# A change to a kernel

A Trainium2 kernel in Tile for eight cores. Each change is traced through the code before it is run; then its result is given, and at the end why.

## The inputs

From the reference program:

~~~python
D_MODEL = 1024
BATCH = 1
SEQ = 256
DEPTH = 1
CONV_DIM = 512
CONV_WIDTH = 31
CONV_GROUPS = 8
N_HEADS = 8
HEAD_DIM = 64
ATTN_DIM = N_HEADS * HEAD_DIM
Q_BLOCK = 128
N_EXPERTS = 64
TOP_K = 8
N_GROUPS = 8
TOPK_GROUPS = 4
EXPERT_DIM = 256
SHARED_DIM = 256
ROUTED_SCALE = 2.5
TOKEN_CHUNK_MAX = 1024
EPS = 1e-6
OFF_CONV = 0
OFF_Q = OFF_CONV + 2 * CONV_DIM
OFF_K = OFF_Q + ATTN_DIM
OFF_V = OFF_K + ATTN_DIM
OFF_F = OFF_V + ATTN_DIM
OFF_GC = OFF_F + N_HEADS
OFF_GA = OFF_GC + D_MODEL
IN_COLS = OFF_GA + D_MODEL
kernel_name = "hybrid_conformer_fox_moe_block"
_drawn_inputs = setup_float32
def setup_float32(seed: int = 0) -> dict:
    key = jax.random.key(0)
    ks = jax.random.split(key, 24)
    L, D = DEPTH, D_MODEL
    f32 = jnp.float32
    def nrm(k, shape, scale):
        return jax.random.normal(k, shape, f32) * scale
    return {
        "x": nrm(ks[0], (BATCH, SEQ, D), 1.0),
        "c": nrm(ks[1], (BATCH, D), 1.0),
        "w_ada": nrm(ks[2], (L, D, 6 * D), 0.1 * D ** -0.5),
        "b_ada": nrm(ks[3], (L, 6 * D), 0.02),
        "norm1_g": 1.0 + nrm(ks[4], (L, D), 0.02),
        "w_in": nrm(ks[5], (L, D, IN_COLS), D ** -0.5),
        "w_dw": nrm(ks[6], (L, CONV_WIDTH, CONV_DIM), CONV_WIDTH ** -0.5),
        "b_dw": nrm(ks[7], (L, CONV_DIM), 0.02),
        "conv_gn_g": 1.0 + nrm(ks[8], (L, CONV_DIM), 0.02),
        "conv_gn_b": nrm(ks[9], (L, CONV_DIM), 0.02),
        "w_conv_out": nrm(ks[10], (L, CONV_DIM, D), CONV_DIM ** -0.5),
        "q_norm_g": 1.0 + nrm(ks[11], (L, HEAD_DIM), 0.02),
        "k_norm_g": 1.0 + nrm(ks[12], (L, HEAD_DIM), 0.02),
        "b_forget": 2.0 + nrm(ks[13], (L, N_HEADS), 0.1),
        "w_attn_out": nrm(ks[14], (L, ATTN_DIM, D), ATTN_DIM ** -0.5),
        "w_out": nrm(ks[15], (L, D, D), D ** -0.5),
        "norm2_g": 1.0 + nrm(ks[16], (L, D), 0.02),
        "w_router": nrm(ks[17], (L, D, N_EXPERTS), D ** -0.5),
        "router_bias": nrm(ks[18], (L, N_EXPERTS), 0.01),
        "w_experts_gate_up": nrm(ks[19], (L, N_EXPERTS, D, 2 * EXPERT_DIM), D ** -0.5),
        "w_experts_down": nrm(ks[20], (L, N_EXPERTS, EXPERT_DIM, D), EXPERT_DIM ** -0.5),
        "w_shared_gate_up": nrm(ks[21], (L, D, 2 * SHARED_DIM), D ** -0.5),
        "w_shared_down": nrm(ks[22], (L, SHARED_DIM, D), SHARED_DIM ** -0.5),
    }
def setup_float32(seed=0):
    import zlib
    import numpy as np
    out = dict(_drawn_inputs(seed))
    spreads = {}
    factors = {'b_ada': 3.036,
     'norm1_g': 8.0,
     'w_dw': 2.863,
     'b_dw': 8.0,
     'conv_gn_g': 8.0,
     'conv_gn_b': 8.0,
     'q_norm_g': 8.0,
     'k_norm_g': 8.0,
     'b_forget': 8.0,
     'w_attn_out': 3.801,
     'norm2_g': 8.0,
     'router_bias': 6.606}
    for name, (base, spread) in spreads.items():
        noise = np.random.default_rng([zlib.crc32(name.encode()), seed]).standard_normal(out[name].shape)
        drawn = base * np.exp(spread * noise) if base else spread * noise
        out[name] = __import__('jax').numpy.asarray(drawn.astype(out[name].dtype))
    for name, factor in factors.items():
        out[name] = (out[name] * factor).astype(out[name].dtype)
    return out
def setup_inputs():
    return {k: jnp.asarray(v).astype(jnp.bfloat16) for k, v in setup_float32(0).items()}
~~~

## The kernel

This version passes the check below.

~~~python
from concourse import bass, mybir
FP = mybir.dt.float32
BF = mybir.dt.bfloat16
AF = mybir.ActivationFunctionType
OP = mybir.AluOpType
AX = mybir.AxisListType
D = 1024
T = 256
KT = 8
OFF_Q, OFF_K, OFF_V, OFF_F, OFF_GC, OFF_GA = 1024, 1536, 2048, 2560, 2568, 3592
GROUPS = [list(range(8))]
EPS = 1e-6
def input_shard_spec():
    ax = ("core_a", "core_b", "hbm")
    return {
        "w_ada": (None, None, ax),
        "w_experts_gate_up": (None, ax, None, None),
        "w_experts_down": (None, ax, None, None),
    }
def kernel(tc, ins, outs):
    nc = tc.nc
    V, S, G, PE, SY = nc.vector, nc.scalar, nc.gpsimd, nc.tensor, nc.sync
    out = outs[0]
    pid = nc.partition_id()
    from contextlib import ExitStack
    with ExitStack() as st:
        cst = st.enter_context(tc.sbuf_pool(name="cst", bufs=1))
        wts = st.enter_context(tc.sbuf_pool(name="wts", bufs=1))
        r1 = st.enter_context(tc.sbuf_pool(name="r1", bufs=1))
        r2 = st.enter_context(tc.sbuf_pool(name="r2", bufs=1))
        r3 = st.enter_context(tc.sbuf_pool(name="r3", bufs=1))
        xch = st.enter_context(tc.sbuf_pool(name="xch", bufs=1))
        S.preload_act_table_set("natural_log_exp_and_others")
        vec = cst.tile([72, 128], BF, name="vec")
        xin = r1.tile([128, 2, D], BF, name="xin", offset=21536)
        SY.dma_start(out=xin[:], in_=ins["x"][0].rearrange("(t p) d -> p t d", p=128))
        wada = r1.tile([128, KT, 768], BF, name="wada", offset=0)
        adav = ins["w_ada"][0].rearrange("(k p) c -> p k c", p=128)
        for i in range(4):
            SY.dma_start(out=wada[:, 2 * i : 2 * i + 2, :], in_=adav[:, 2 * i : 2 * i + 2, :])
        S.dma_start(out=vec[64:72, :], in_=ins["c"][0, :].rearrange("(r p) -> r p", p=128))
        S.dma_start(out=vec[0:48, :], in_=ins["b_ada"][0].rearrange("(r p) -> r p", p=128))
        S.dma_start(out=vec[48:56, :], in_=ins["norm1_g"][0].rearrange("(r p) -> r p", p=128))
        S.dma_start(out=vec[56:64, :], in_=ins["norm2_g"][0].rearrange("(r p) -> r p", p=128))
        dw = cst.tile([31, 2, 64], BF, name="dw")
        bdw = cst.tile([1, 64], BF, name="bdw")
        gnv = cst.tile([128, 2], BF, name="gnv")
        qkg = cst.tile([64, 2], BF, name="qkg")
        bfg = cst.tile([128, 1], BF, name="bfg")
        for j in range(2):
            S.dma_start(out=dw[:, j, :], in_=ins["w_dw"][0][:, bass.ds(pid * 64, 64)])
        xown = cst.tile([32, D], BF, name="xown")
        S.dma_start(out=xown[:], in_=ins["x"][0, bass.ds(pid * 32, 32), :])
        win = r1.tile([128, KT, 577], BF, name="win", offset=12288)
        winv = ins["w_in"][0].rearrange("(k p) c -> p k c", p=128)
        sections = []
        pos = 0
        for off, n in ((OFF_Q, 64), (OFF_K, 64), (OFF_V, 64), (OFF_F, 1), (0, 64), (512, 64), (OFF_GC, 128), (OFF_GA, 128)):
            sections.append((pos, off, n))
            pos += n
        def load_win(i):
            pos, off, n = sections[i]
            SY.dma_start(out=win[:, :, pos : pos + n], in_=winv[:, :, bass.ds(pid * n + off, n)])
        for i in range(4):
            load_win(i)
        modl = xch.tile([128, 6], FP, name="modl")
        moda = xch.tile([128, 8, 6], FP, name="moda")
        gc_s, ga_s = [xch.tile([128, 8, 32], FP, name=f"g{i}_s") for i in "ca"]
        gc_r, ga_r = [xch.tile([128, 8, 32], FP, name=f"g{i}_r") for i in "ca"]
        u_s = xch.tile([128, 8, 64], BF, name="u_s")
        u_r = xch.tile([128, 8, 64], BF, name="u_r")
        o_s = xch.tile([128, 8, 64], BF, name="o_s")
        o_r = xch.tile([128, 8, 64], BF, name="o_r")
        h_s = xch.tile([128, 256], BF, name="h_s")
        h_r = xch.tile([128, 8, 256], BF, name="h_r")
        cw_s = xch.tile([64, 32], BF, name="cw_s")
        cw_r = xch.tile([8, 8, 32], BF, name="cw_r")
        parts = ((0, 4), (4, 6), (6, 8))
        y_r = [xch.tile([128, 8, 32 * (b - a)], BF, name=f"y_r{i}") for i, (a, b) in enumerate(parts)]
        f_s = [xch.tile([32, 128 * (b - a)], BF, name=f"f_s{i}") for i, (a, b) in enumerate(parts)]
        f_all = xch.tile([128, 8, 256], BF, name="f_all")
        f_r = [f_all[16 * a : 16 * b] for a, b in parts]
        cc = st.enter_context(
            tc.collective(
                replica_groups=GROUPS,
                shared_outs=[moda[:], gc_r[:], ga_r[:], u_r[:], o_r[:], h_r[:], cw_r[:], *[a[:] for a in y_r + [f_all]]],
                sems=13,
            )
        )
        def send(i, dst, src, **kw):
            inc = cc.remote_dma_broadcast_einops(dst, src, remote_sem=cc.sems[i], **kw)
            cc.wait_inc(cc.sems[i], inc, acquire=[dst])
        def rsqrt(dst, src, scale, n, pool):
            p = src.shape[0]
            ln = pool.tile([p, n], FP, name="ln", bufs=2)
            S.activation(ln[:], src, AF.Ln, bias=eps[:p], scale=scale)
            S.activation(dst, ln[:], AF.Exp, scale=-0.5)
        w1 = st.enter_context(tc.sbuf_pool(name="w1", bufs=1))
        p1 = st.enter_context(tc.psum_pool(name="p1", bufs=1))
        def ps(shape, dt=FP):
            return p1.tile(shape, dt, name="ps", bufs=8)
        idf = cst.tile([128, 128], FP, name="idf")
        G.memset(idf[:], 0.0)
        G.affine_select(out=idf[:], in_=idf[:], compare_op=OP.not_equal, fill=1.0, base=0, pattern=[[-1, 128]], channel_multiplier=1)
        idb = cst.tile([128, 128], BF, name="idb")
        V.tensor_copy(idb[:], idf[:])
        onf = cst.tile([128, 128], FP, name="onf")
        G.memset(onf[:], 1.0)
        onb = cst.tile([2, 128], BF, name="onb")
        G.memset(onb[:], 1.0)
        eps = cst.tile([128, 1], FP, name="eps")
        G.memset(eps[:], EPS)
        ntri = cst.tile([128, 256], BF, name="ntri")
        G.memset(ntri[:], -1.0)
        G.affine_select(out=ntri[:], in_=ntri[:], compare_op=OP.is_ge, fill=0.0, base=0, pattern=[[1, 256]], channel_multiplier=-1)
        msk = cst.tile([128, 128], BF, name="msk")
        G.memset(msk[:], 0.0)
        G.affine_select(out=msk[:], in_=msk[:], compare_op=OP.is_ge, fill=-1e30, base=0, pattern=[[-1, 128]], channel_multiplier=1)
        us = cst.tile([128, 286], BF, name="us")
        G.memset(us[:, 0:30], 0.0)
        st.enter_context(tc.manual_schedule())
        zz = cst.tile([128, 512], BF, name="zz")
        G.memset(zz[:], 0.0)
        def warm(n):
            w_ = ps([128, 512])
            for _ in range(n):
                PE.matmul(w_[:], lhsT=zz[:, 0:128], rhs=zz[:], start=True, stop=True)
        def gate(ap):
            G.memset(ap, 0.0)
        ssx = w1.tile([128, 2], FP, name="ssx")
        xnT = r2.tile([128, KT, T], FP, name="xnT", offset=0)
        sqx = r2.tile([128, 2, D], FP, name="sqx", offset=8192)
        xT = [ps([128, 4, T], BF) for _ in range(2)]
        for k in range(KT):
            for t in range(2):
                PE.transpose(xT[k // 4][:, k % 4, t * 128 : (t + 1) * 128], xin[:, t, k * 128 : (k + 1) * 128], idb[:])
        S.activation(sqx[:, 0, :], xin[:, 0, :], AF.Square, accum_out=ssx[:, 0:1])
        V.scalar_tensor_tensor(out=sqx[:, 1, :], in0=xin[:, 1, :], scalar=1.0, in1=xin[:, 1, :], op0=OP.mult, op1=OP.mult, accum_out=ssx[:, 1:2])
        rsx = w1.tile([128, 2], FP, name="rsx")
        rsqrt(rsx[:], ssx[:], 1.0 / D, 2, w1)
        rsxb = w1.tile([128, 2, 128], FP, name="eg")
        V.tensor_copy(rsxb[:], rsx[:].unsqueeze(2).to_broadcast([128, 2, 128]))
        vps = ps([128, 72], BF)
        PE.transpose(vps[:], vec[:], idb[:72, :72])
        vT = cst.tile([128, 72], FP, name="vT")
        V.tensor_copy(vT[:], vps[:])
        rbp = ps([128, T])
        for t in range(2):
            PE.matmul(rbp[:, t * 128 : (t + 1) * 128], lhsT=rsxb[:, t, :], rhs=idf[:], start=True, stop=True)
        rbs = w1.tile([128, T], FP, name="u32")
        ec = w1.tile([128, 8], FP, name="ec")
        S.activation(ec[:], vT[:, 64:72], AF.Exp, scale=-1.0)
        S.copy(rbs[:], rbp[:])
        V.tensor_scalar(out=ec[:], in0=ec[:], scalar1=1.0, scalar2=None, op0=OP.add)
        V.reciprocal(ec[:], ec[:])
        sc = w1.tile([128, 8], FP, name="sc")
        V.tensor_tensor(out=sc[:], in0=vT[:, 64:72], in1=ec[:], op=OP.mult)
        schl = w1.tile([128, 8, 2], BF, name="schl")
        V.tensor_copy(schl[:, :, 0], sc[:])
        V.tensor_tensor(out=schl[:, :, 1], in0=sc[:], in1=schl[:, :, 0], op=OP.subtract)
        wtp = ps([128, 31], BF)
        PE.transpose(wtp[:], dw[:].rearrange("p a b -> p (a b)"), idb[:31, :31])
        xo_ps = ps([128, KT, 32], BF)
        for k in range(KT):
            PE.transpose(xo_ps[:, k, :], xown[:, k * 128 : (k + 1) * 128], idb[:32, :32])
        mps = ps([128, 6, 2])
        for k in range(KT):
            for i in range(6):
                PE.matmul(mps[:, i, :], lhsT=wada[:, k, i * 128 : (i + 1) * 128], rhs=schl[:, k, :], start=(k == 0 and i == 0), stop=(k == KT - 1), skip_group_check=True)
        warm(8)
        V.tensor_reduce(out=modl[:], in_=mps[:], axis=AX.X, op=OP.add)
        inc = cc.remote_dma_broadcast_einops(moda[:], modl[:], remote_sem=cc.sems[0], repeat="R p f -> S p R f")
        gate(win[0:1, 0, 193:194])
        cc.wait_inc(cc.sems[0], inc, acquire=[moda[:]])
        for i in range(4, 8):
            load_win(i)
        SY.dma_start(out=bfg[:], in_=ins["b_forget"][0:1, bass.ds(pid, 1)].partition_broadcast(128))
        SY.dma_start(out=qkg[:, 0:1], in_=ins["q_norm_g"][0, :].unsqueeze(1))
        SY.dma_start(out=qkg[:, 1:2], in_=ins["k_norm_g"][0, :].unsqueeze(1))
        SY.dma_start(out=bdw[:], in_=ins["b_dw"][:, bass.ds(pid * 64, 64)])
        wc = r3.tile([128, 4, D], BF, name="wc", offset=0)
        SY.dma_start(out=wc[:], in_=ins["w_conv_out"][0].rearrange("(r p) n -> p r n", p=128))
        for h in range(2):
            SY.dma_start(out=gnv[h * 64 : h * 64 + 64, 0:1], in_=ins["conv_gn_g"][0, bass.ds(pid * 64, 64)].unsqueeze(1))
            SY.dma_start(out=gnv[h * 64 : h * 64 + 64, 1:2], in_=ins["conv_gn_b"][0, bass.ds(pid * 64, 64)].unsqueeze(1))
        wa = r3.tile([128, 4, D], BF, name="wa", offset=8192)
        SY.dma_start(out=wa[:], in_=ins["w_attn_out"][0].rearrange("(r p) n -> p r n", p=128))
        wo = r3.tile([128, KT, D], BF, name="wo", offset=16384)
        for i in range(2):
            SY.dma_start(out=wo[:, 4 * i : 4 * i + 4], in_=ins["w_out"][0].rearrange("(k p) n -> p k n", p=128)[:, 4 * i : 4 * i + 4])
        wr = cst.tile([128, KT, 64], BF, name="wr")
        SY.dma_start(out=wr[:], in_=ins["w_router"][0].rearrange("(k p) n -> p k n", p=128))
        rb = cst.tile([32, 64], BF, name="rb")
        SY.dma_start(out=rb[:], in_=ins["router_bias"][0:1, :].partition_broadcast(32))
        wsg = wts.tile([128, KT, 512], BF, name="wsg")
        wsgv = ins["w_shared_gate_up"][0].rearrange("(k p) n -> p k n", p=128)
        wsd = wts.tile([128, 2, D], BF, name="wsd")
        wg, wd = [None] * 8, [None] * 8
        late_g = {5: (r2, 0), 6: (r1, 0), 7: (r1, 8192)}
        late_d = {4: (r2, 12288), 5: (r2, 8192), 6: (r1, 16384), 7: (r1, 20480)}
        def load_expert(e, which, gated=False):
            late = (late_g, late_d)[which]
            shape = ([128, KT, 512], [128, 2, D])[which]
            nm = f"w{'gd'[which]}{e}"
            if e in late:
                a = late[e][0].tile(shape, BF, name=nm, offset=late[e][1])
            else:
                a = wts.tile(shape, BF, name=nm)
            if gated:
                gate(a[0:1, 0, 0:1])
            src = ins[("w_experts_gate_up", "w_experts_down")[which]][0, e]
            SY.dma_start(out=a[:], in_=src.rearrange("(k p) n -> p k n", p=128))
            (wg, wd)[which][e] = a
        for k2 in range(4):
            V.tensor_tensor(out=xnT[:, 2 * k2 : 2 * k2 + 2, :], in0=xT[k2 // 2][:, 2 * (k2 % 2) : 2 * (k2 % 2) + 2, :], in1=rbs[:].unsqueeze(1).to_broadcast([128, 2, T]), op=OP.mult)
        wdw = w1.tile([128, 31], FP, name="wdw")
        V.tensor_copy(wdw[:], wtp[:])
        id2 = w1.tile([128, 64], FP, name="id2")
        V.tensor_tensor(out=id2[:], in0=idf[:, 0:64], in1=idf[:, 64:128], op=OP.add)
        dg = w1.tile([128, 32, 64], BF, name="dg")
        xoT = cst.tile([128, KT, 32], FP, name="xoT")
        S.copy(xoT[:], xo_ps[:])
        mod = cst.tile([128, 48], FP, name="mod")
        V.tensor_tensor(out=mod[:], in0=moda[:].rearrange("p r f -> p (r f)"), in1=vT[:, 0:48], op=OP.add)
        a1 = cst.tile([128, 8], FP, name="a1")
        V.scalar_tensor_tensor(out=a1[:], in0=mod[:, 8:16], scalar=1.0, in1=vT[:, 48:56], op0=OP.add, op1=OP.mult)
        shl = w1.tile([128, 8, 2], BF, name="shl")
        V.tensor_copy(shl[:, :, 0], mod[:, 0:8])
        V.tensor_tensor(out=shl[:, :, 1], in0=mod[:, 0:8], in1=shl[:, :, 0], op=OP.subtract)
        swp = ps([2, 193])
        for k in range(KT):
            PE.matmul(swp[:], lhsT=shl[:, k, :], rhs=win[:, k, 0:193], start=(k == 0), stop=(k == KT - 1))
        hh = r2.tile([128, KT, T], BF, name="hh", offset=8192)
        hl = r2.tile([128, KT, T], BF, name="hl", offset=12288)
        for k in range(KT):
            if k in (1, 3, 6):
                (V if k == 1 else G).tensor_scalar(out=hh[:, k, :], in0=xnT[:, k, :], scalar1=a1[:, k : k + 1], scalar2=None, op0=OP.mult)
            else:
                S.mul(hh[:, k, :], xnT[:, k, :], a1[:, k : k + 1])
            if k == 4:
                sws = w1.tile([2, 2, 193], BF, name="sws")
                S.copy(sws[:, 0, :], swp[:])
                V.tensor_tensor(out=sws[:, 1, :], in0=swp[:], in1=sws[:, 0, :], op=OP.subtract)
            V.scalar_tensor_tensor(out=hl[:, k, :], in0=xnT[:, k, :], scalar=a1[:, k : k + 1], in1=hh[:, k, :], op0=OP.mult, op1=OP.subtract)
        G.tensor_tensor(out=dg[:, 0:31], in0=id2[:].unsqueeze(1).to_broadcast([128, 31, 64]), in1=wdw[:].unsqueeze(2).to_broadcast([128, 31, 64]), op=OP.mult)
        q_ = ps([128, 2, 193])
        for k in range(KT):
            for t in range(2):
                for j, hx in enumerate((hh, hl)):
                    PE.matmul(q_[:, t, :], lhsT=hx[:, k, t * 128 : (t + 1) * 128], rhs=win[:, k, 0:193], start=(k == 0 and j == 0 and t == 0), stop=False, skip_group_check=True)
        for t in range(2):
            for j in range(2):
                PE.matmul(q_[:, t, :], lhsT=onb[:], rhs=sws[:, j, :], start=False, stop=(j == 1), skip_group_check=True)
        def projT(p_, c0, ks):
            for k in ks:
                for j, hx in enumerate((hh, hl)):
                    PE.matmul(p_[:], lhsT=win[:, k, c0 : c0 + 128], rhs=hx[:, k, :], start=(k == 0 and j == 0), stop=(k == KT - 1 and j == 1))
        ag, gc, ga = ps([128, T]), ps([128, T]), ps([128, T])
        projT(ag, 193, range(8))
        bps = ps([128, 3, 2])
        for i in range(3):
            for k in range(KT):
                PE.matmul(bps[:, i, :], lhsT=win[:, k, 193 + 128 * i : 321 + 128 * i], rhs=shl[:, k, :], start=(k == 0), stop=(k == KT - 1))
        sqj = w1.tile([128, 2, 128], FP, name="sqj")
        S.activation(sqj[:], q_[:, :, 0:128], AF.Square)
        bf32 = w1.tile([128, 1], FP, name="bf32")
        V.tensor_copy(bf32[:], bfg[:])
        fl = w1.tile([128, 2], FP, name="fl")
        V.tensor_scalar(out=fl[:], in0=q_[:, :, 192], scalar1=bf32[:], scalar2=None, op0=OP.add)
        fa = w1.tile([128, 2], FP, name="fa")
        V.scalar_tensor_tensor(out=fa[:], in0=fl[:], scalar=-1.0, in1=fl[:], op0=OP.mult, op1=OP.min)
        ssq = w1.tile([128, 4], FP, name="ssq")
        V.tensor_reduce(out=ssq[:], in_=sqj[:].rearrange("p t (j d) -> p (t j) d", j=2), axis=AX.X, op=OP.add)
        fe = w1.tile([128, 2], FP, name="fe")
        S.activation(fe[:], fa[:], AF.Exp)
        S.activation(fe[:], fe[:], AF.Ln, bias=onf[:, 0:1])
        rsq = w1.tile([128, 4], FP, name="rsq")
        rsqrt(rsq[:], ssq[:], 1.0 / 64, 4, w1)
        lf = w1.tile([128, 2], FP, name="lf")
        V.scalar_tensor_tensor(out=lf[:], in0=fl[:], scalar=0.0, in1=fe[:], op0=OP.min, op1=OP.subtract)
        qkn = w1.tile([128, 2, 2, 64], FP, name="qkn")
        V.tensor_tensor(out=qkn[:], in0=q_[:, :, 0:128].rearrange("p t (j d) -> p t j d", j=2), in1=rsq[:].rearrange("p (t j) -> p t j", t=2).unsqueeze(3).to_broadcast([128, 2, 2, 64]), op=OP.mult)
        bia3 = w1.tile([128, 3], FP, name="bia3")
        V.tensor_reduce(out=bia3[:], in_=bps[:], axis=AX.X, op=OP.add)
        eg = w1.tile([64, T], FP, name="eg")
        V.tensor_scalar(out=eg[:], in0=ag[64:128, :], scalar1=bia3[64:128, 0:1], scalar2=-40.0, op0=OP.add, op1=OP.max)
        S.activation(eg[:], eg[:], AF.Exp, scale=-1.0)
        lfl = w1.tile([128, 2, 2], BF, name="lfl")
        V.tensor_copy(lfl[:, :, 0], lf[:])
        V.tensor_tensor(out=lfl[:, :, 1], in0=lf[:], in1=lfl[:, :, 0], op=OP.subtract)
        lfb = w1.tile([128, 2, 2, 128], BF, name="lfb")
        G.tensor_copy(lfb[:], lfl[:].unsqueeze(3).to_broadcast([128, 2, 2, 128]))
        gqk = w1.tile([64, 2], FP, name="gqk")
        V.tensor_copy(gqk[:], qkg[:])
        gnf = w1.tile([128, 4], FP, name="gnf")
        V.tensor_copy(gnf[:, 0:2], gnv[:])
        V.tensor_scalar(out=gnf[:, 2:4], in0=gnv[:], scalar1=-1.0, scalar2=None, op0=OP.mult)
        gg = w1.tile([64, 1], FP, name="gg")
        V.scalar_tensor_tensor(out=gg[:], in0=gqk[:, 0:1], scalar=0.125, in1=gqk[:, 1:2], op0=OP.mult, op1=OP.mult)
        projT(gc, 321, range(3))
        qkT = ps([64, 2, T])
        for j in range(2):
            for t in range(2):
                PE.transpose(qkT[:, j, t * 128 : (t + 1) * 128], qkn[:, t, j, :], idf[:])
        projT(gc, 321, range(3, 8))
        qkh = w1.tile([64, 2, T], BF, name="qkh")
        qkl = w1.tile([64, 2, T], BF, name="qkl")
        S.mul(qkh[:, 0, :], qkT[:, 0, :], gg[:])
        S.copy(qkh[:, 1, :], qkT[:, 1, :])
        S.activation(eg[:], eg[:], AF.Ln, bias=onf[:64, 0:1])
        S.activation(eg[:], eg[:], AF.Exp, scale=-1.0)
        V.scalar_tensor_tensor(out=qkl[:, 0, :], in0=qkT[:, 0, :], scalar=gg[:], in1=qkh[:, 0, :], op0=OP.mult, op1=OP.subtract)
        V.tensor_tensor(out=qkl[:, 1, :], in0=qkT[:, 1, :], in1=qkh[:, 1, :], op=OP.subtract)
        u32 = w1.tile([64, T], FP, name="u32")
        V.scalar_tensor_tensor(out=u32[:], in0=ag[0:64, :], scalar=bia3[0:64, 0:1], in1=eg[:], op0=OP.add, op1=OP.mult)
        S.copy(us[0:64, 30:], u32[:])
        V.tensor_tensor(out=us[64:128, 30:], in0=u32[:], in1=us[0:64, 30:], op=OP.subtract)
        vhl = w1.tile([128, 2, 2, 2, 64], BF, name="vhl")
        vb = q_[:, :, 128:192].unsqueeze(2).to_broadcast([128, 2, 2, 64])
        S.copy(vhl[:, :, 0], vb)
        prb = w1.tile([128, 2, T], FP, name="prb")
        mx = w1.tile([128, 2], FP, name="mx")
        sm = w1.tile([128, 2], FP, name="sm")
        ri = w1.tile([128, 2], FP, name="ri")
        ss = [None, None]
        for t in (1, 0):
            n = 128 * (t + 1)
            s_ = ss[t] = ps([128, T])
            first = True
            for t2 in range(t + 1):
                for j in range(2):
                    PE.matmul(s_[:, t2 * 128 : n], lhsT=lfb[:, t2, j, :], rhs=ntri[:, 0 : n - t2 * 128], start=first, stop=False, skip_group_check=True)
                    first = False
            PE.matmul(s_[:, n - 128 : n], lhsT=idb[:], rhs=msk[:], start=False, stop=False, skip_group_check=True)
            for i, (a, b) in enumerate(((qkh, qkh), (qkl, qkh), (qkh, qkl))):
                PE.matmul(s_[:, :n], lhsT=a[:, 0, t * 128 : (t + 1) * 128], rhs=b[:, 1, :n], start=False, stop=(i == 2), skip_group_check=True)
            V.tensor_reduce(out=mx[:, t : t + 1], in_=s_[:, :n], axis=AX.X, op=OP.max, negate=True)
            S.activation(prb[:, t, :n], s_[:, :n], AF.Exp, bias=mx[:, t : t + 1], accum_out=sm[:, t : t + 1])
        mv = w1.tile([128, 2, 2], FP, name="mv")
        rg = w1.tile([128, 2], FP, name="rg")
        cvs = [None, None]
        ey = w1.tile([128, 2, 128], FP, name="ey")
        y32 = w1.tile([128, 2, 128], FP, name="y32")
        def conv(t):
            cv = cvs[t] = ps([128, 64])
            PE.matmul(cv[:], lhsT=onb[0:1, :], rhs=bdw[:], start=True, stop=False)
            for k in range(31):
                PE.matmul(cv[:], lhsT=us[:, t * 128 + k : t * 128 + k + 128], rhs=dg[:, k, :], start=False, stop=(k == 30))
        def norm_stats(t):
            bs = w1.tile([128, 6], FP, name="bs", bufs=2)
            V.bn_stats(out=bs[:], in_=cvs[t][:])
            V.bn_aggr(out=mv[:, t, :], in_=bs[:])
            rsqrt(rg[:, t : t + 1], mv[:, t, 1:2], 1.0, 1, w1)
        def norm_apply(t):
            cn = w1.tile([128, 2, 64], FP, name="cn", bufs=2)
            V.tensor_scalar(out=cn[:], in0=cvs[t][:].unsqueeze(1).to_broadcast([128, 2, 64]), scalar1=mv[:, t, 0:1], scalar2=rg[:, t : t + 1], op0=OP.subtract, op1=OP.mult)
            return cn
        yT = ps([128, 2, 128])
        def turn(t, cn):
            PE.transpose(yT[:, t, :], cn[:].rearrange("p a b -> p (a b)"), idf[:])
        A2A = dict(rearrange="R p S f -> S p R f")
        conv(0)
        V.tensor_tensor(out=vhl[:, :, 1], in0=vb, in1=vhl[:, :, 0], op=OP.subtract)
        V.tensor_scalar(out=gc_s[:], in0=gc[:].rearrange("p (s f) -> p s f", s=8), scalar1=bia3[:, 1:2], scalar2=-40.0, op0=OP.add, op1=OP.max)
        conv(1)
        send(1, gc_r[:], gc_s[:], **A2A)
        norm_stats(0)
        for t in (1, 0):
            n = 128 * (t + 1)
            V.reciprocal(ri[:, t : t + 1], sm[:, t : t + 1])
            V.tensor_scalar(out=prb[:, t, :n], in0=prb[:, t, :n], scalar1=ri[:, t : t + 1], scalar2=None, op0=OP.mult)
        cn0 = norm_apply(0)
        ptp = ps([128, 3, 128])
        for i, (t, t2) in ((1, (1, 0)), (2, (1, 1)), (0, (0, 0))):
            PE.transpose(ptp[:, i, :], prb[:, t, t2 * 128 : (t2 + 1) * 128], idf[:])
        turn(0, cn0)
        norm_stats(1)
        cn1 = norm_apply(1)
        pth = w1.tile([128, 3, 128], BF, name="pth")
        ptl = w1.tile([128, 3, 128], BF, name="ptl")
        S.copy(pth[:], ptp[:])
        V.tensor_tensor(out=ptl[:], in0=ptp[:], in1=pth[:], op=OP.subtract)
        projT(ga, 449, range(4))
        turn(1, cn1)
        S.activation(ey[:], yT[:], AF.Exp, bias=gnf[:, 3:4], scale=gnf[:, 2:3])
        V.tensor_scalar(out=y32[:], in0=yT[:], scalar1=gnf[:, 0:1], scalar2=gnf[:, 1:2], op0=OP.mult, op1=OP.add)
        V.tensor_scalar(out=ey[:], in0=ey[:], scalar1=1e18, scalar2=None, op0=OP.min)
        S.activation(ey[:], ey[:], AF.Ln, bias=onf[:, 0:1])
        S.activation(ey[:], ey[:], AF.Exp, scale=-1.0)
        ops_ = ps([128, T])
        for t, blks in ((1, ((1, 0), (2, 1))), (0, ((0, 0),))):
            terms = [(i, t2, a, b) for a, b in ((0, pth), (1, pth), (0, ptl)) for i, t2 in blks]
            for n, (i, t2, a, b) in enumerate(terms):
                PE.matmul(ops_[:, t * 128 : (t + 1) * 128], lhsT=vhl[:, t2, a].rearrange("p a d -> p (a d)"), rhs=b[:, i, :], start=(n == 0), stop=(n == len(terms) - 1))
        projT(ga, 449, range(4, 8))
        ov = ops_[:].rearrange("p (s f) -> p s f", s=8)
        V.tensor_copy(o_s[:, :, 0:32], ov)
        V.tensor_tensor(out=o_s[:, :, 32:64], in0=ov, in1=o_s[:, :, 0:32], op=OP.subtract)
        send(3, o_r[:], o_s[:], **A2A)
        V.tensor_scalar(out=ga_s[:], in0=ga[:].rearrange("p (s f) -> p s f", s=8), scalar1=bia3[:, 2:3], scalar2=-40.0, op0=OP.add, op1=OP.max)
        send(12, ga_r[:], ga_s[:], **A2A)
        V.tensor_tensor(out=y32[:], in0=y32[:], in1=ey[:], op=OP.mult)
        tv = y32[:].rearrange("p t (s f) -> p (t s) f", s=4)
        S.copy(u_s[:, :, 0:32], tv)
        V.tensor_tensor(out=u_s[:, :, 32:64], in0=tv, in1=u_s[:, :, 0:32], op=OP.subtract)
        inc1 = cc.remote_dma_broadcast_einops(u_r[:], u_s[:], remote_sem=cc.sems[2], **A2A)
        gate(wsg[0:1, 0, 0:1])
        SY.dma_start(out=wsg[:], in_=wsgv)
        SY.dma_start(out=wsd[:], in_=ins["w_shared_down"][0].rearrange("(k p) n -> p k n", p=128))
        load_expert(0, 0)
        load_expert(0, 1)
        cc.wait_inc(cc.sems[2], inc1, acquire=[u_r[:]])
        def pairs(src, nm):
            c_ = w1.tile([128, 4, 64], BF, name=nm)
            v_ = src[:].rearrange("p (i j) f -> p i j f", j=2)
            V.tensor_copy(c_[0:64], v_[0:64, :, 0, :])
            V.tensor_copy(c_[64:128], v_[64:128, :, 1, :])
            return c_
        def sigm(src, nm):
            s_ = w1.tile([128, 8, 32], FP, name=nm)
            S.activation(s_[:], src[:], AF.Exp, scale=-1.0)
            S.activation(s_[:], s_[:], AF.Ln, bias=onf[:, 0:1])
            S.activation(s_[:], s_[:], AF.Exp, scale=-1.0)
            return s_
        def yproj(w_, src):
            p_ = [ps([128, 4, 64]) for _ in range(2)]
            for nt in range(8):
                for r in range(4):
                    PE.matmul(p_[nt // 4][:, nt % 4, :], lhsT=w_[:, r, nt * 128 : (nt + 1) * 128], rhs=src[:, r, :], start=(r == 0), stop=(r == 3))
            return p_
        def half(t, h):
            return t[:, 4 * h : 4 * h + 4]
        def fold(dst, p_, h):
            V.tensor_reduce(out=half(dst, h), in_=p_[h][:].rearrange("p k (j t) -> p k t j", j=2), axis=AX.X, op=OP.add)
        def tt(dst, x_, y_, op, h, eng=None):
            (eng or V).tensor_tensor(out=half(dst, h), in0=half(x_, h), in1=half(y_, h), op=op)
        def bk(ap):
            return ap.unsqueeze(2).to_broadcast([128, KT, 32])
        warm(5)
        oc = pairs(o_r, "oc_")
        a2 = cst.tile([128, 8], FP, name="a2")
        V.scalar_tensor_tensor(out=a2[:], in0=mod[:, 32:40], scalar=1.0, in1=vT[:, 56:64], op0=OP.add, op1=OP.mult)
        pa = yproj(wa, oc)
        sgc = sigm(gc_r, "eg")
        uc = pairs(u_r, "uc_")
        pc = yproj(wc, uc)
        sga = sigm(ga_r, "u32")
        ya = w1.tile([128, KT, 32], FP, name="sqj")
        yc = w1.tile([128, KT, 32], FP, name="qkn")
        mg = w1.tile([128, KT, 64], BF, name="qkh")
        for h in range(2):
            fold(ya, pa, h)
        fold(yc, pc, 0)
        tt(yc, yc, sgc, OP.mult, 0)
        tt(ya, ya, sga, OP.mult, 0)
        tt(yc, yc, ya, OP.add, 0)
        fold(yc, pc, 1)
        S.copy(half(mg, 0)[:, :, 0:32], half(yc, 0))
        tt(yc, yc, sgc, OP.mult, 1)
        tt(ya, ya, sga, OP.mult, 1)
        V.tensor_tensor(out=half(mg, 0)[:, :, 32:64], in0=half(yc, 0), in1=half(mg, 0)[:, :, 0:32], op=OP.subtract)
        tt(yc, yc, ya, OP.add, 1)
        S.copy(half(mg, 1)[:, :, 0:32], half(yc, 1))
        V.tensor_tensor(out=half(mg, 1)[:, :, 32:64], in0=half(yc, 1), in1=half(mg, 1)[:, :, 0:32], op=OP.subtract)
        warm(4)
        xp = [ps([128, 4, 64]) for _ in range(2)]
        for kh in range(2):
            for nt in range(8):
                for k in range(4 * kh, 4 * kh + 4):
                    PE.matmul(xp[nt // 4][:, nt % 4, :], lhsT=wo[:, k, nt * 128 : (nt + 1) * 128], rhs=mg[:, k, :], start=(k == 0 and nt % 4 == 0), stop=(k == KT - 1), skip_group_check=True)
        x1 = w1.tile([128, KT, 32], FP, name="qkl")
        x1k = cst.tile([128, KT, 32], FP, name="x1k")
        sq = w1.tile([128, KT, 32], FP, name="lfb")
        h2 = w1.tile([128, KT, 32], FP, name="vhl")
        rp = ps([128, 32])
        g1b, a2b = bk(mod[:, 16:24]), bk(a2[:])
        for h in range(2):
            fold(x1, xp, h)
            tt(x1, x1, g1b, OP.mult, h)
            tt(x1k, x1, xoT, OP.add, h)
            S.activation(half(sq, h), half(x1k, h), AF.Square)
            tt(h2, x1k, a2b, OP.mult, h, G)
            for k in range(4 * h, 4 * h + 4):
                PE.matmul(rp[:], lhsT=onf[:], rhs=sq[:, k, :], start=(k == 0), stop=(k == KT - 1))
        warm(5)
        rs2 = w1.tile([128, 32], FP, name="rs2")
        rsqrt(rs2[:], rp[:], 1.0 / D, 32, w1)
        V.tensor_tensor(out=h2[:], in0=h2[:], in1=rs2[:].unsqueeze(1).to_broadcast([128, KT, 32]), op=OP.mult)
        h2h = h_s[:].rearrange("p (k t) -> p k t", k=KT)
        V.tensor_tensor(out=h2h, in0=h2[:], in1=bk(mod[:, 24:32]), op=OP.add)
        inc4 = cc.remote_dma_broadcast_einops(h_r[:], h_s[:], remote_sem=cc.sems[4], repeat="R p f -> S p R f")
        load_expert(1, 0, gated=True)
        load_expert(1, 1)
        load_expert(2, 0)
        cc.wait_inc(cc.sems[4], inc4, acquire=[h_r[:]])
        V.tensor_tensor(out=h2[:], in0=h2[:], in1=bk(mod[:, 24:32]), op=OP.add)
        h2l = w1.tile([128, KT, 32], BF, name="h2l")
        V.tensor_tensor(out=h2l[:], in0=h2[:], in1=h2h, op=OP.subtract)
        warm(5)
        lp = ps([32, 64])
        for i, x_ in enumerate((h2h, h2l)):
            for k in range(KT):
                PE.matmul(lp[:], lhsT=x_[:, k, :], rhs=wr[:, k, :], start=(i == 0 and k == 0), stop=(i == 1 and k == KT - 1))
        sp = ps([128, 4, 32])
        for f in range(4):
            for k in range(KT):
                PE.matmul(sp[:, f, :], lhsT=wsg[:, k, f * 128 : (f + 1) * 128], rhs=h2h[:, k, :], start=(k == 0), stop=(k == KT - 1))
        y_s = [r3.tile([128, 8, 32 * (b - a)], BF, name=f"y_s{i}", offset=512 * a) for i, (a, b) in enumerate(parts)]
        cwb = r3.tile([128, 8, T], BF, name="cwb", offset=12288)
        acts = [r3.tile([128, 2, T], BF, name=f"ac{e}", offset=4096 + 1024 * e) for e in range(8)]
        sgs = [r3.tile([128, 2, T], BF, name=f"sg{e}", offset=16384 + 1024 * e) for e in range(2)]
        ucs = [r3.tile([128, 2, T], BF, name=f"uc{e}", offset=18432 + 1024 * e) for e in range(2)]
        acc = [None] * 8
        hsel = [r3.tile([128, KT, T], BF, name=f"hs{i}", offset=20480 + 4096 * i) for i in range(2)]
        rkb = r3.tile([128, 6, T], BF, name="rkb", offset=28672)
        iot = r3.tile([128, T], BF, name="iot", offset=31744)
        G.iota(iot[:], [[1, T]], base=1, channel_multiplier=0, allow_small_or_imprecise_dtypes=True)
        pcol = w1.tile([128, 2], FP, name="pcol")
        G.iota(pcol[:], [[128, 2]], base=1, channel_multiplier=1, allow_small_or_imprecise_dtypes=True)
        def gate_up_half(e, p_, j):
            for f in range(2):
                dst = p_[:, f, :].rearrange("p (r t) -> p r t", r=8)
                for k in range(KT):
                    PE.matmul(dst, lhsT=wg[e][:, k, j * 256 + f * 128 : j * 256 + f * 128 + 128], rhs=h_r[:, :, k * 32 : (k + 1) * 32], start=(k == 0), stop=(k == KT - 1))
        def act(e, up):
            uc = ucs[e % 2]
            V.tensor_tensor(out=uc[:], in0=up[:], in1=cwb[:, e, :].unsqueeze(1).to_broadcast([128, 2, T]), op=OP.mult)
            V.tensor_tensor(out=acts[e][:], in0=uc[:], in1=sgs[e % 2][:], op=OP.mult)
        def down(e, part):
            for nt in range(*parts[part]):
                if acc[nt] is None:
                    if nt < 6:
                        b_ = ps([128, 2, T])
                        acc[nt], acc[nt + 1] = b_[:, 0, :], b_[:, 1, :]
                    else:
                        b_ = ps([128, T])
                        acc[nt] = b_[:]
                for k in range(2):
                    PE.matmul(acc[nt], lhsT=wd[e][:, k, nt * 128 : (nt + 1) * 128], rhs=acts[e][:, k, :], start=(e == 0 and k == 0 and (nt >= 6 or nt % 2 == 0)), stop=(e == 7 and k == 1), skip_group_check=True)
        def evac(part):
            a, b = parts[part]
            yv = y_s[part][:].rearrange("p s (n t) -> p s n t", n=b - a)
            for nt in range(a, b):
                src, g2 = acc[nt].rearrange("p (s t) -> p s t", s=8), mod[:, 40 + nt : 41 + nt]
                if nt in (0, 1, 6):
                    V.tensor_scalar(out=yv[:, :, nt - a, :], in0=src, scalar1=g2, scalar2=None, op0=OP.mult)
                else:
                    S.mul(yv[:, :, nt - a, :], src, g2)
            send(6 + part, y_r[part][:], y_s[part][:], rearrange="R p S f -> S p R f")
        def finish1(part):
            a, b = parts[part]
            fp = ps([128, 32 * (b - a)])
            PE.matmul(fp[:], lhsT=idf[:], rhs=xs[:, a:b, :].rearrange("p k t -> p (k t)"), start=True, stop=False)
            if part == 2:
                warm(6)
            for r in range(8):
                PE.matmul(fp[:], lhsT=idb[:], rhs=y_r[part][:, r, :], start=False, stop=(r == 7))
            return fp
        def finish2(part, fp):
            a, b = parts[part]
            n = b - a
            fb = w1.tile([128, 4, 32], BF, name="fb", bufs=2)
            V.tensor_copy(fb[:, :n], fp[:].rearrange("p (k t) -> p k t", k=n))
            ft = ps([32, 512], BF)
            for k in range(n):
                PE.transpose(ft[:, k * 128 : (k + 1) * 128], fb[:, k, :], idb[:])
            V.tensor_copy(f_s[part][:], ft[:, : n * 128])
            send(9 + part, f_r[part], f_s[part][:], repeat="R p (q f) -> S (q p) R f", sizes={"q": n // 2})
            for q in range(n // 2):
                c0 = a * 128 + q * 256
                SY.dma_start(out=out[0][:, c0 : c0 + 256].rearrange("(r p) f -> p r f", r=8), in_=f_r[part][q * 32 : (q + 1) * 32])
        gp0, up0 = ps([128, 2, T]), ps([128, 2, T])
        gate_up_half(0, gp0, 0)
        gate_up_half(0, up0, 1)
        scr = w1.tile([32, 64], FP, name="scr")
        S.activation(scr[:], lp[:], AF.Exp, scale=-1.0)
        S.copy(hsel[0][:].rearrange("p k (r t) -> p k r t", r=8), h_r[:].rearrange("p r (k t) -> p k r t", k=KT))
        w1_hn = w1.tile([128, 2, D], BF, name="dg")
        hn_ps = [ps([128, KT, 128], BF) for _ in range(2)]
        for t in range(2):
            for k in range(KT):
                PE.transpose(hn_ps[t][:, k, :], hsel[0][:, k, t * 128 : (t + 1) * 128], idb[:])
        V.tensor_scalar(out=scr[:], in0=scr[:], scalar1=1.0, scalar2=None, op0=OP.add)
        V.reciprocal(scr[:], scr[:])
        bia = w1.tile([32, 64], FP, name="bia")
        V.tensor_tensor(out=bia[:], in0=scr[:], in1=rb[:], op=OP.add)
        g8 = w1.tile([32, 8, 8], FP, name="g8")
        for g in range(8):
            V.max(out=g8[:, g, :], in_=bia[:, g * 8 : (g + 1) * 8])
        gs = w1.tile([32, 8], FP, name="gs")
        V.tensor_tensor(out=gs[:], in0=g8[:, :, 0], in1=g8[:, :, 1], op=OP.add)
        gt8 = w1.tile([32, 8], FP, name="gt8")
        V.max(out=gt8[:], in_=gs[:])
        V.memset(gt8[:, 4:8], 3e38)
        gr = w1.tile([32, 8], FP, name="gr")
        V.match_replace(out=gr[:], in_to_replace=gt8[:], in_values=gs[:], imm_value=-3e30)
        pen = w1.tile([32, 8], FP, name="pen")
        V.tensor_tensor(out=pen[:], in0=gr[:], in1=gs[:], op=OP.is_equal)
        b3 = bia[:].rearrange("p (g e) -> p g e", g=8)
        V.scalar_tensor_tensor(out=b3, in0=pen[:].unsqueeze(2).to_broadcast([32, 8, 8]), scalar=-1e30, in1=b3, op0=OP.mult, op1=OP.add)
        t8 = w1.tile([32, 8], FP, name="t8")
        V.max(out=t8[:], in_=bia[:])
        rep = w1.tile([32, 64], FP, name="rep")
        V.match_replace(out=rep[:], in_to_replace=t8[:], in_values=bia[:], imm_value=-3e30)
        sel = w1.tile([32, 64], FP, name="sel")
        V.tensor_tensor(out=sel[:], in0=rep[:], in1=bia[:], op=OP.not_equal)
        wsum = w1.tile([32, 1], FP, name="wsum")
        cw = w1.tile([32, 64], FP, name="cw")
        V.scalar_tensor_tensor(out=cw[:], in0=sel[:], scalar=1.0, in1=scr[:], op0=OP.mult, op1=OP.mult, accum_out=wsum[:])
        V.reciprocal(wsum[:], wsum[:])
        V.tensor_scalar(out=cw[:], in0=cw[:], scalar1=wsum[:], scalar2=2.5, op0=OP.mult, op1=OP.mult)
        sa = w1.tile([128, 2, 32], FP, name="sa")
        S.activation(sa[:], sp[:, 0:2, :], AF.Silu)
        sb = w1.tile([128, 2, 32], BF, name="sb")
        V.tensor_tensor(out=sb[:], in0=sa[:], in1=sp[:, 2:4, :], op=OP.mult)
        S.activation(sgs[0][:], gp0[:], AF.Silu)
        for t in range(2):
            S.copy(w1_hn[:, t, :], hn_ps[t][:].rearrange("p k n -> p (k n)"))
        cwp = ps([64, 32])
        PE.transpose(cwp[:], cw[:], idf[:32, :32])
        V.tensor_copy(cw_s[:], cwp[:])
        inc5 = cc.remote_dma_broadcast_einops(cw_r[:], cw_s[:], remote_sem=cc.sems[5], rearrange="R (S e) t -> S e R t")
        load_expert(2, 1, gated=True)
        for e in range(3, 8):
            load_expert(e, 0)
            load_expert(e, 1)
        cc.wait_inc(cc.sems[5], inc5, acquire=[cw_r[:]])
        sdp = ps([128, KT, 32])
        for nt in range(8):
            for k in range(2):
                PE.matmul(sdp[:, nt, :], lhsT=wsd[:, k, nt * 128 : (nt + 1) * 128], rhs=sb[:, k, :], start=(k == 0), stop=(k == 1))
        xs = cst.tile([128, KT, 32], FP, name="xs")
        V.tensor_tensor(out=xs[:], in0=sdp[:], in1=bk(mod[:, 40:48]), op=OP.mult)
        V.tensor_tensor(out=xs[:], in0=xs[:], in1=x1k[:], op=OP.add)
        cwr = cw_r[:].rearrange("p r t -> p (r t)")
        mk = w1.tile([8, T], BF, name="sqj")
        V.tensor_scalar(out=mk[:], in0=cwr, scalar1=0.0, scalar2=None, op0=OP.is_gt)
        rk = w1.tile([8, T], FP, name="lfb")
        V.tensor_tensor_scan(out=rk[:], data0=onf[0:8, 0:1].to_broadcast([8, T]), data1=mk[:], initial=0.0, op0=OP.mult, op1=OP.add)
        rkm = w1.tile([8, T], BF, name="qkn")
        V.tensor_tensor(out=rkm[:], in0=rk[:], in1=mk[:], op=OP.mult)
        sels = [w1.tile([128, 2, T], BF, name=nm) for nm in ("eg", "u32")]
        selTs = [w1.tile([128, 2, T], BF, name=nm) for nm in ("ey", "y32")]
        ans = [w1.tile([128, 2, T], BF, name=nm) for nm in ("qkh", "qkl")]
        for an in ans:
            G.memset(an[:, 1, :], 0.0)
        def make_sel(e):
            for t in range(2):
                V.tensor_scalar(out=sels[e % 2][:, t, :], in0=iot[:], scalar1=rm[:, t, e : e + 1], scalar2=None, op0=OP.is_equal)
        def make_selT(e):
            for c in range(2):
                V.tensor_scalar(out=selTs[e % 2][:, c, :], in0=rkb[:, e - 2, :], scalar1=pcol[:, c : c + 1], scalar2=None, op0=OP.is_equal)
        def bcast(dst, src, e):
            cp = ps([128, 2, T])
            for j in range(2):
                PE.matmul(cp[:, j, :], lhsT=idb[0:8, e + j : e + j + 1].to_broadcast([8, 128]), rhs=src, start=True, stop=True)
            S.copy(dst, cp[:])
        gp1, up1 = ps([128, 2, T]), ps([128, 2, T])
        gate_up_half(1, gp1, 0)
        bcast(cwb[:, 0:2, :], cwr, 0)
        npz = ps([1, 8])
        PE.matmul(npz[:], lhsT=rk[:, T - 1 : T], rhs=idf[0:8, 0:8], start=True, stop=True)
        rmp = ps([128, 2, 8], BF)
        for t in range(2):
            PE.transpose(rmp[:, t, :], rkm[:, t * 128 : (t + 1) * 128], idb[0:8, 0:8])
        ni = w1.tile([1, 2, 8], mybir.dt.int32, name="ni")
        V.tensor_scalar(out=ni[:, 0, :], in0=npz[:], scalar1=1.0, scalar2=None, op0=OP.max)
        nx = w1.tile([1, 8], FP, name="nx")
        V.tensor_scalar(out=nx[:], in0=npz[:], scalar1=128.0, scalar2=127.0, op0=OP.is_gt, op1=OP.mult)
        V.tensor_scalar(out=ni[:, 1, :], in0=nx[:], scalar1=1.0, scalar2=None, op0=OP.add)
        rm = w1.tile([128, 2, 8], FP, name="rm")
        V.tensor_copy(rm[:], rmp[:])
        make_sel(2)
        why = "clamped to 1 from below, and no expert has more than all 256 tokens"
        shp, shm = {}, {}
        def lengths(engs, pat):
            kinds = {PE: mybir.EngineType.PE, S: mybir.EngineType.Activation, V: mybir.EngineType.DVE}
            for row, regs, p in ((0, shp, pat), (1, shm, lambda m: pat(m, 128))):
                if row and V in engs:
                    engs = [g for g in engs if g is not V]
                if not engs:
                    continue
                _, vals = nc.values_load_multi_w_load_instructions(
                    ni[0:1, row, 2:8], engines={kinds[g] for g in engs}, min_val=1, max_val=256, skip_runtime_bounds_check_because=why
                )
                for g in engs:
                    regs[g] = [g.shape_register(6 * row + i) for i in range(6)]
                    for i in range(0, 6, 3):
                        g.move_shape(regs[g][i : i + 3], [p(v) for v in vals[i : i + 3]])
        def dyn(g, ap, e, regs=None):
            return ap.shape_from_register((regs or shp)[g][e - 2])
        bcast(rkb[:, 0:2, :], rkm[:], 2)
        bcast(cwb[:, 2:4, :], cwr, 2)
        gate_up_half(1, up1, 1)
        S.activation(sgs[1][:], gp1[:], AF.Silu)
        act(0, up0)
        lengths([PE], lambda n, w=256: [(1, n)])
        lengths([S, V], lambda n, w=256: [(1, n), (w if w == 256 else 128, 2)])
        hnat = w1_hn
        def gather(e, engs=(S, V)):
            for b in range(4):
                g_ = ps([128, 2, T])
                for kk in range(2):
                    k = 2 * b + kk
                    for t in range(2):
                        PE.matmul(dyn(PE, g_[:, kk, :], e), lhsT=hnat[:, t, k * 128 : (k + 1) * 128], rhs=dyn(PE, sels[e % 2][:, t, :], e), start=(t == 0), stop=(t == 1))
                g = engs[b % 2]
                hv, gv = dyn(g, hsel[e % 2][:, 2 * b : 2 * b + 2, :], e), dyn(g, g_[:], e)
                if g is S:
                    S.activation(hv, gv, AF.Copy)
                else:
                    V.tensor_copy(hv, gv)
        def gate_up_s(e):
            gp, up = ps([128, 2, T]), ps([128, 2, T])
            for f in range(4):
                for k in range(KT):
                    PE.matmul(dyn(PE, (gp, up)[f // 2][:, f % 2, :], e), lhsT=wg[e][:, k, f * 128 : (f + 1) * 128], rhs=dyn(PE, hsel[e % 2][:, k, :], e), start=(k == 0), stop=(k == KT - 1))
            S.activation(dyn(S, sgs[e % 2][:], e), dyn(S, gp[:], e), AF.Silu)
            V.tensor_copy(dyn(V, ucs[e % 2][:], e), dyn(V, up[:], e))
            V.tensor_tensor(out=ucs[e % 2][:], in0=ucs[e % 2][:], in1=sgs[e % 2][:], op=OP.mult)
        def turn_s(e):
            tp = ps([128, 2, T], BF)
            an = ans[e % 2]
            for f in range(2):
                PE.transpose(tp[:, 0, f * 128 : (f + 1) * 128], ucs[e % 2][:, f, 0:128], idb[:])
            for f in range(2):
                PE.matmul(dyn(PE, tp[:, 1, f * 128 : (f + 1) * 128], e, shm), lhsT=ucs[e % 2][:, f, 128:256], rhs=dyn(PE, idb[:], e, shm), is_transpose=True, start=True, stop=True)
            S.copy(an[:, 0, :], tp[:, 0, :])
            S.activation(dyn(S, an[:, 1, :].rearrange("p (f n) -> p f n", f=2), e, shm), dyn(S, tp[:, 1, :].rearrange("p (f n) -> p f n", f=2), e, shm), AF.Copy)
        def expand(e):
            xp_ = ps([128, 2, T])
            an, sT = ans[e % 2], selTs[e % 2]
            for f in range(2):
                PE.matmul(xp_[:, f, :], lhsT=an[:, 0, f * 128 : (f + 1) * 128], rhs=sT[:, 0, :], start=True, stop=False, skip_group_check=True)
                for h in range(2):
                    hs_ = slice(h * 128, h * 128 + 128)
                    PE.matmul(dyn(PE, xp_[:, f, hs_], e, shm), lhsT=an[:, 1, f * 128 : (f + 1) * 128], rhs=dyn(PE, sT[:, 1, hs_], e, shm), start=False, stop=True, skip_group_check=True)
            V.tensor_tensor(out=acts[e][:], in0=xp_[:], in1=cwb[:, e, :].unsqueeze(1).to_broadcast([128, 2, T]), op=OP.mult)
        make_sel(3)
        gather(2, (S, S))
        act(1, up1)
        down(0, 0)
        gate_up_s(2)
        gather(3)
        make_selT(2)
        bcast(rkb[:, 2:4, :], rkm[:], 4)
        down(1, 0)
        turn_s(2)
        make_selT(3)
        make_sel(4)
        for e in range(3, 7):
            gate_up_s(e)
            expand(e - 1)
            gather(e + 1)
            make_selT(e + 1)
            if e < 6:
                make_sel(e + 2)
            if e == 3:
                bcast(cwb[:, 4:6, :], cwr, 4)
                bcast(rkb[:, 4:6, :], rkm[:], 6)
            elif e == 4:
                bcast(cwb[:, 6:8, :], cwr, 6)
            if e > 3:
                down(e - 2, 0)
            else:
                down(0, 1)
                down(1, 1)
                warm(1)
            turn_s(e)
        down(5, 0)
        expand(6)
        gate_up_s(7)
        down(6, 0)
        turn_s(7)
        down(2, 1)
        down(3, 1)
        expand(7)
        down(4, 1)
        down(5, 1)
        down(7, 0)
        evac(0)
        down(6, 1)
        down(7, 1)
        evac(1)
        down(0, 2)
        down(1, 2)
        fp0 = finish1(0)
        down(2, 2)
        down(3, 2)
        finish2(0, fp0)
        down(4, 2)
        fp1 = finish1(1)
        down(5, 2)
        down(6, 2)
        finish2(1, fp1)
        down(7, 2)
        evac(2)
        finish2(2, finish1(2))
~~~

## The check

Each version is built for the chip and then run in the instruction-level simulator with its race detector on. The run must end, and the outputs must be finite and agree with the reference within bounds. A version can fail by a data race, a semaphore race, a deadlock, NaN or inf, wrong values, a read of memory that it has not written, or a refusal by the build. The simulator fills memory that was never written with NaN and refuses most reads of bytes that still belong to an earlier tile. Tile gives a tile its slot at its first write; tiles of one tag take their slots in the order in which the code first writes them, while other ready work may be reordered; a deadlock over slots is found when the kernel is built. The race detector takes semaphore waits and drains, with what follows from them, as order. Queue order serves between TensorE's matmuls and transposes, except in the row-tile case below; on another engine it does not order a compute instruction's write after an earlier compute instruction's read, whatever the distance. It also counts as data races, when nothing orders them, two engines on one PSUM bank and 32-partition quadrant, reads included; two matmuls from different row tiles of one tiling mode into one bank and quadrant; and two Pool instructions in which different Q7 cores both read or both write the same 16 partitions, the cores being counted from each operand's start partition. A wait on an engine's compute instruction covers its earlier compute instructions. Most reads of SBUF or PSUM bytes last written under another tensor's name are refused, padding included.

## Change 1, to the kernel above

~~~diff
--- before.py
+++ after.py
@@ -474,14 +474,18 @@
         h2 = w1.tile([128, KT, 32], FP, name="vhl")
         rp = ps([128, 32])
         g1b, a2b = bk(mod[:, 16:24]), bk(a2[:])
+        sqr = w1.tile([128, 2, 32], FP, name="sqr")
         for h in range(2):
             fold(x1, xp, h)
+            if h:
+                V.tensor_reduce(out=sqr[:, 0, :], in_=half(sq, 0).rearrange("p k t -> p t k"), axis=AX.X, op=OP.add)
             tt(x1, x1, g1b, OP.mult, h)
             tt(x1k, x1, xoT, OP.add, h)
             S.activation(half(sq, h), half(x1k, h), AF.Square)
             tt(h2, x1k, a2b, OP.mult, h, G)
-            for k in range(4 * h, 4 * h + 4):
-                PE.matmul(rp[:], lhsT=onf[:], rhs=sq[:, k, :], start=(k == 0), stop=(k == KT - 1))
+            if h:
+                V.tensor_reduce(out=sqr[:, 1, :], in_=half(sq, 1).rearrange("p k t -> p t k"), axis=AX.X, op=OP.add)
+            PE.matmul(rp[:], lhsT=onf[:], rhs=sqr[:, h, :], start=(h == 0), stop=(h == 1))
         warm(5)
         rs2 = w1.tile([128, 32], FP, name="rs2")
         rsqrt(rs2[:], rp[:], 1.0 / D, 32, w1)
~~~

### Trace

1. The diff, hunk by hunk.
 - A new tile `sqr`, [128, 2, 32] FP in `w1`, under its own name: 256 bytes per partition.
 - In trip `h == 1`, after `fold`, a VectorE reduce of `half(sq, 0)` into `sqr[:, 0, :]`.
 - In trip `h == 1`, after the GpSimd `tt(h2, ...)`, a VectorE reduce of `half(sq, 1)` into `sqr[:, 1, :]`.
 - The eight matmuls into `rp` become one per trip, reading `sqr[:, h, :]`, with `start=(h == 0)` and `stop=(h == 1)`. No semaphore, send or `ps` allocation changes.

2. Shapes and operand legality. `half(sq, 0)` is `sq[:, 0:4]`, [128, 4, 32]. The rearrange gives [128, 32, 4], and reducing X leaves [128, 32], which is the shape of `sqr[:, 0, :]`. The partition dimension stays first, and source and destination are both FP in SBUF. VectorE reduces along the free dimension, the direction the Trainium skill's VectorE page allows. The matmul has `onf` [128, 128] and a moving operand [128, 32], with output `rp` [128, 32] at 128 bytes per partition, inside one bank. These shapes fit.

3. Does the arithmetic survive? Formerly `rp` summed `onf.T @ sq[:, k, :]` over k = 0..7. With `sqr[:, 0]` equal to the sum over k = 0..3 and `sqr[:, 1]` to the sum over k = 4..7, two matmuls would give the same total up to rounding. Flags: trip 0 starts and trip 1 stops, so one group covers the bank. As algebra it holds, provided each half of `sqr` is filled before its matmul.

4. Is the source `sq` ready for each reduce? `S.activation(half(sq, 0), ...)` is issued in trip 0, before the first reduce in trip 1. `S.activation(half(sq, 1), ...)` precedes the second reduce in trip 1. Both are cross-engine reads after writes of a tile that Tile tracks, so waits are generated. `sq` takes the `lfb` name again: 8 x 32 x 4 = 1024 bytes against the older 2 x 2 x 128 x 2 = 1024, unchanged by the diff.

5. Who writes `sqr` before each matmul? Running the loop in written order:
 - Trip h = 0: `fold(x1, xp, 0)`; `if h:` is false and skipped; two `tt` on V; the Square into `half(sq, 0)`; `tt(h2, ...)` on G; the second `if h:` is false and skipped; then `PE.matmul(rp[:], lhsT=onf[:], rhs=sqr[:, 0, :], start=True, stop=False)`.
 - Trip h = 1: `fold(x1, xp, 1)`; `V.tensor_reduce(out=sqr[:, 0, :], ...)`; the `tt`s; the Square; G; `V.tensor_reduce(out=sqr[:, 1, :], ...)`; then the matmul on `sqr[:, 1, :]`, `start=False, stop=True`.
 The `PE.matmul` line stands at loop level, not under either `if h:`, so it runs in trip 0.

6. Could an earlier write reach `sqr[:, 0, :]`? The name `sqr` occurs only in the added lines: its creation, the two reduces and the matmul. No memset or other tile carries that name. The sole writer of index 0 is the reduce in trip 1, which follows the matmul of trip 0 in the code.

7. Could dependence tracking put the reduce first? The trace records the matmul as an earlier reader, so the reduce of trip 1 becomes a write after that read and must wait for it. `tc.manual_schedule()` has been entered as well. Ordering therefore enforces the wrong direction: the first matmul consumes bytes that have no data yet, and the reduce of index 0 is never read by any later instruction. The read also comes before the tile's first write, the point at which a slot is given.

8. Downstream. If the read were let through, the fresh bytes hold NaN, which passes through `rp` into `rsqrt(rs2[:], rp[:], ...)`, then `h2`, `h_s` and the broadcast at `cc.sems[4]`, contaminating every core. The trip 1 matmul adds onto that and cannot clear it, since it has `start=False`.

9. Remaining places. The second half is sound: its reduce precedes its matmul on another engine, with a tracked dependence. `warm(5)` uses a different `ps` tile. The added 256 bytes are small growth.

10. Weighing. One fault is certain on every schedule: the trip 0 matmul reads `sqr[:, 0, :]` before any instruction has written it. NaN would be its consequence, and a build objection to a tile read before its first write is possible but not shown by the printed lines. The forecast is a read of never-written memory.

Verdict before the run: it reads memory that it has not written, or goes out of bounds (chance of passing: 2 in 100).

### Result

The version read memory that it had not written, or went out of bounds.

~~~text
concourse.bass_interp.WorkerFailure: Worker process crashed during simulation: 1 (exit code 1), 2 (exit code 1), 3 (exit code 1), 4 (exit code 1), 5 (exit code 1), 6 (exit code 1), 7 (exit code 1), 8 (exit code 1)
Worker 1 raised RuntimeError: Attempt to read data for sbuf tensor sqr_913 (id: 125) accessed memory that's uninitialized
(The other workers' errors are in this exception's `raised`, and on stderr.)
~~~

## Trying a fix

Step 5 found this fault: `sqr_913` in the message is the tile `sqr`, whose index 0 the matmul at loop level reads in trip 0. The repair must issue both matmuls after both reduces, which keeps the deferred reduce and the two-matmul sum.

~~~diff
--- before.py
+++ after.py
@@ -486,5 +486,6 @@
             if h:
                 V.tensor_reduce(out=sqr[:, 1, :], in_=half(sq, 1).rearrange("p k t -> p t k"), axis=AX.X, op=OP.add)
-            PE.matmul(rp[:], lhsT=onf[:], rhs=sqr[:, h, :], start=(h == 0), stop=(h == 1))
+                for j in range(2):
+                    PE.matmul(rp[:], lhsT=onf[:], rhs=sqr[:, j, :], start=(j == 0), stop=(j == 1))
         warm(5)
         rs2 = w1.tile([128, 32], FP, name="rs2")
~~~

Both matmuls now stand under the second `if h:`, after both halves of `sqr` are written, and Tile tracks those reads. The order of first writes among the `ps` tiles stays `xp`, `rp`, then the tile of `warm(5)`, and no tile is added. The remaining risks are a small rounding difference that could move a router choice and a later fault that the crash hid. Both weigh little. Chance of passing: 93 in 100.

The patched version passed the check.

The run confirms that `sqr` is filled before it is read and that the values agree; the patched version was not run on a chip. The patch cures the fault. "The repair must issue both matmuls after both reduces" is too strong: the first matmul needs only the reduce of index 0, and could stand right after it in trip 1. What is given up is the matmul work of trip 0.

## Why change 1 failed

Tile takes dependencies from the order in which the code issues instructions. A producer that comes later in the code becomes a write after the read, and no wait can put it first. Before the change each trip's matmuls read only the slices of `sq` that the Square of the same trip had just written, so every read had its producer ahead of it.

A chip would be harmed too (not run): by the code, `rp` would take stale bytes in place of the first half's sum, and `rs2` and `h2` would be wrong on every core. Nothing in the printed code would catch it.

The trace in hindsight. Steps 5 and 6 decided it, and both hold: the loop run by hand shows the read ahead of its sole writer. The result settles step 10's doubt about "a build objection to a tile read before its first write": the build went through and the simulator raised the error. Step 8's NaN path was conditional and was not reached, since the read itself was refused. Step 9 called the second half sound; the patched version keeps that reduce, and the matmul on that half with the same flags.

To carry over. When a loop's work is replaced by guarded partial results, check that each consumer left outside the guard has its producer ahead of it in the order of issue, whether in the same trip, in an earlier one or before the loop, starting with trip 0.
